# A change to a kernel

A Trainium2 kernel in Tile. Each change is traced through the code before it is run; then its result is given, and at the end why.

## The inputs

From the reference program:

~~~python
D_MODEL = 1024
BATCH = 1
SEQ = 256
DEPTH = 2
GRID_W = 64
MEM_LEN = 256
HEAD_DIM = 64
Q_BLOCK = 128
ROPE_THETA = 10000.0
LN_EPS = 1e-5
RMS_EPS = 1e-6
NA_HEADS = 4
NA_ROWS = 8
NA_COLS = 16
GQA_HEADS = 8
GQA_KV_HEADS = 2
GQA_GROUP = GQA_HEADS // GQA_KV_HEADS
MLA_HEADS = 4
MLA_Q_RANK = 256
MLA_KV_RANK = 128
MLA_NOPE = 64
MLA_ROPE = 32
MLA_V = 64
N_BRANCH = 3
A_WIDTH = NA_HEADS * HEAD_DIM
B_WIDTH = GQA_HEADS * HEAD_DIM
C_WIDTH = MLA_HEADS * MLA_V
IN_SPLITS = (A_WIDTH, A_WIDTH, A_WIDTH,
             B_WIDTH, GQA_KV_HEADS * HEAD_DIM, GQA_KV_HEADS * HEAD_DIM,
             MLA_Q_RANK, MLA_KV_RANK, MLA_ROPE,
             N_BRANCH * D_MODEL)
IN_COLS = sum(IN_SPLITS)
MEM_HEADS = 4
MEM_HEAD_DIM = D_MODEL // MEM_HEADS
D_FF = ((8 * D_MODEL // 3 + 127) // 128) * 128
N_EXPERTS = 8
TOP_K = 2
N_DENSE = (DEPTH + 1) // 2
N_MOE = DEPTH // 2
ALPHA = (2 * DEPTH) ** 0.25
BETA = (8 * DEPTH) ** -0.25
ATT_HEADS = D_MODEL // HEAD_DIM
MAX_REACH = 2048
def setup_inputs(seed=0):
    out = dict(first_inputs(seed))
    for name, value in second_inputs(seed + 1).items():
        if name != "x":
            out[name + "_2"] = value
    return out
def setup_inputs(seed=0):
    import zlib
    import numpy as np
    out = dict(_drawn_inputs(seed))
    spreads = {}
    factors = {'na_rpb': 2.83,
     'gqa_q_norm': 8.0,
     'gqa_k_norm': 8.0,
     'mla_q_norm': 4.377,
     'mla_kv_norm': 3.814,
     'ssm_a_re_2': 200.0,
     'ssm_glu_b_2': 8.0,
     'ssm_a_im_2': 30.76,
     'ssm_log_dt_2': 34.648,
     'ssm_b_re_2': 42.792,
     'ssm_b_im_2': 42.856,
     'ssm_c_re_2': 43.44,
     'ssm_c_im_2': 42.568}
    for name, (base, spread) in spreads.items():
        noise = np.random.default_rng([zlib.crc32(name.encode()), seed]).standard_normal(out[name].shape)
        drawn = base * np.exp(spread * noise) if base else spread * noise
        out[name] = jnp.asarray(drawn.astype(out[name].dtype))
    for name, factor in factors.items():
        out[name] = (out[name] * factor).astype(out[name].dtype)
    return out
~~~

## The kernel

This version passes the check below. Parts that the changes do not touch are left out, as marked.

~~~python
import math
from contextlib import ExitStack, contextmanager, nullcontext
import numpy as np
import concourse.bass as bass
import concourse.tile as tile
from concourse import mybir
from concourse.bass import ds, ts
F32 = mybir.dt.float32
F32R = mybir.dt.float32r
I32 = mybir.dt.int32
BF16 = mybir.dt.bfloat16
AF = mybir.ActivationFunctionType
# ... lines 13 to 15 left out
P = 128
T = 256
D = 1024
DEPTH = 2
ALPHA = (2 * DEPTH) ** 0.25
LN_EPS = 1e-5
RMS_EPS = 1e-6
D_FF = 2816
NE = 8
NEG = -1e30
RAW, WHL, LNF = 6, 4, 2
QB = "naqk"
# ... lines 28 to 35 stand in the diff
SPW = 4
EO = True
V0, V1, V2, V3 = (0, 512), (512, 512), (512, 256), (768, 256)
# ... lines 39 to 45 stand in the diff
XR, RR = 4, 2
ER, EX, EL, EY = 3, 1, 5, 24
EARLY = ([(0, i) for i in range(4, 9)] + [(ER, i) for i in range(5)] + [(EL, 0), (EL, 1)],
         [(EX, 16), (EX, 17), (0, EY)])
def AFF(nc):
    return nc.gpsimd
def ROTE(nc):
    return nc.vector
def NRM(nc):
    return nc.vector
HT = 128
# ... lines 57 to 64 left out
        self.at = [(x, k) for x in xs for k in range(x[0].shape[1])]
# ... lines 66 to 73 left out
class Net:
    def __init__(self, ctx, tc, I):
        self.tc, self.nc, self.I = tc, tc.nc, I
        nc = self.nc
        E = ctx.enter_context
        self.const = E(tc.tile_pool(name="const", bufs=1))
        self.rawpool, self.rawat = E(tc.tile_pool(name="raw", bufs=RAW)), dict(tag="raw")
        self.wh = E(tc.tile_pool(name="wh", bufs=WHL))
        self.wl = E(tc.tile_pool(name="wl", bufs=WHL))
        self.keep = E(tc.tile_pool(name="keep", bufs=1))
        self.act = None
        self.sm = E(tc.tile_pool(name="sm", bufs=2))
# ... lines 86 to 90 left out
        self.after = None
        self.step = None
        self.ring, self.ringat = None, -1
        self.cst = {}
        for n in ("ident", "pp"):
# ... lines 96 to 98 left out
        self.ident = self.cst["ident"]
        self.pp = self.cst["pp"]
    @contextmanager
    def phase(self, name):
        with self.tc.tile_pool(name=name, bufs=1, reuse_waits="tile") as p:
# ... lines 104 to 106 left out
    def mmps(self, name="ps", tag="ps"):
        return self.pm.tile([P, 512], F32, tag=tag, name=name, bufs={"ps": 3, "sc": 2, "pv": 1}[tag])
    def tps(self, name="tp"):
        return self.pt.tile([P, 512], F32, tag="tp", name=name)
    def bcast(self, row, n, tag, bufs=1):
        t = self.keep.tile([P, n], F32, tag=tag, name=tag, bufs=bufs)
        self.rowload(t, row)
        return t
    def rsqrt(self, out, var, n, eps, scale=1.0):
        v = self.nc.vector
        ve = self.sm.tile([P, n], F32, tag="rs_v", name="rs_v", bufs=3)
        t = self.sm.tile([P, n], F32, tag="rs_t", name="rs_t", bufs=3)
        v.tensor_scalar(ve, var, scale, eps, op0=ALU.mult, op1=ALU.add)
# ... lines 120 to 122 left out
        for _ in range(3):
# ... lines 124 to 130 left out
    def fetch(self, src, name="w"):
        k, n = src.shape
        raw = None
# ... lines 134 to 140 left out
        self.fetched = self.nc.sync.dma_start(raw, src.rearrange("(k p) c -> p k c", p=P))
        return raw
    def wtile(self, src, name="w"):
        nc = self.nc
        k, n = src.shape
        kb = k // P
        raw = self.ready.pop((src.tensor.name, src.offset), None)
        if raw is None:
            raw = self.fetch(src, name)
        self.turn += 1
        sub = nc.vector
        after = None
        if self.spare or self.share and self.turn % self.share == 0:
            sub, after = nc.gpsimd, self.after if self.spare else None
            self.spare = max(0, self.spare - 1)
        queue = self.tc.issue_after(after.ins) if after else nullcontext()
# ... lines 157 to 160 left out
        else:
            step = max(1, 1024 // n)
            parts = [(raw[:, a:min(kb, a + step)], a, min(kb, a + step)) for a in range(0, kb, step)]
        for r, a, b in parts:
            nc.scalar.copy(H[:, a:b], r)
            with queue:
                sub.tensor_tensor(L[:, a:b], r, H[:, a:b].bitcast(F32), op=ALU.subtract)
        return H, L
    def split(self, src, H, L, scale=None):
        nc = self.nc
        if scale is None:
            ins = nc.scalar.copy(H, src)
            nc.vector.tensor_tensor(L, src, H.bitcast(F32), op=ALU.subtract)
        else:
            ins = nc.scalar.activation(H, src, AF.Copy, scale=scale)
            nc.vector.scalar_tensor_tensor(L, src, scale, H.bitcast(F32), op0=ALU.mult, op1=ALU.subtract)
        return ins
    def mm3(self, ps, sH, sL, mH, mL, first, last, skip=False):
        mm = self.nc.tensor.matmul
        mm(ps, sH, mH, start=first, stop=False, skip_group_check=skip)
        mm(ps, sL, mH, start=False, stop=False, skip_group_check=skip)
        mm(ps, sH, mL, start=False, stop=last, skip_group_check=skip)
    def xT(self, kb, tag, bufs=1):
        pool = self.act
        if tag == "x":
            pool, bufs = self.keep, 2
# ... lines 187 to 189 left out
    def lin_tok(self, x, w, c0, n, evac, name="w", tag="ps", lag=False):
        xH, xL = x[0], x[1]
        kb = w.shape[0] // P
        steps = list(range(0, kb, 2))
        ps = [self.mmps(tag=tag) for _ in range(2)]
        tail = steps[-WHL:] if lag else []
        late = []
        def go(h, a, H, L):
            for k in range(a, min(kb, a + 2)):
                self.mm3(ps[h][:, :n], xH[:, k, ts(h, P)], xL[:, k, ts(h, P)], H[:, k - a], L[:, k - a],
                         k == 0, k == kb - 1)
        for a in steps:
            H, L = self.wtile(w[a * P:min(kb, a + 2) * P, c0:c0 + n], name)
            go(0, a, H, L)
            if a in tail:
                late.append((1, a, H, L))
            else:
                go(1, a, H, L)
        if lag:
            evac(0, ps[0][:, :n])
        for q in late:
            go(*q)
        for h in range(1 if lag else 0, 2):
            evac(h, ps[h][:, :n])
    def lin_tok_pair(self, x, w, evac):
        for c in range(2):
            self.lin_tok(x, w, 512 * c, 512, evac(c), name="wpo", tag=("ps", "sc")[c], lag=(c == 1))
    def lin_feat(self, x, w, c0, n, evac, name="w", tag="ps"):
        for c in range(0, n, 2 * P):
            ps = self.mmps(tag=tag)
            self.feat_mm(x, w, c0 + c, [ps[:, ts(i, T)] for i in range(2)], name, bank=True)
            for i in range(2):
                evac(c // P + i, ps[:, ts(i, T)])
    def feat_mm(self, x, w, c0, outs, name="w", bank=False):
        n = len(outs) - 1
        kb = w.shape[0] // P
        for a in range(0, kb, 4):
            b = min(kb, a + 4)
            H, L = self.wtile(w[a * P:b * P, c0:c0 + P * len(outs)], name)
# ... lines 229 to 232 left out
    def transpose_to(self, src, x, k0, half, nblk, gcol=None, bcol=None, scale=None):
        nc = self.nc
        xH, xL = x
        for a in range(0, nblk, 4):
            b = min(nblk, a + 4)
            tp = self.tps()
            for k in range(a, b):
                nc.tensor.transpose(tp[:, ts(k - a, P)], src[:, ts(k, P)], self.ident)
            dst = slice(k0 + a, k0 + b)
            hh, ll = xH[:, dst, ts(half, P)], xL[:, dst, ts(half, P)]
            src3 = tp[:, :(b - a) * P].rearrange("p (k t) -> p k t", t=P)
            if gcol is None:
                self.split(src3, hh, ll, scale)
# ... lines 246 to 248 left out
            else:
                for k in range(a, b):
                    g, o = gcol[:, k:k + 1], bcol[:, k:k + 1]
                    f = src3[:, k - a]
                    if a == 0:
                        nc.scalar.activation(f, f, AF.Identity, scale=g, bias=o)
# ... lines 255 to 260 left out
    def ln_stats(self, r, st=None):
        v = self.nc.vector
        mv = self.sm.tile([P, 2], F32, tag="ln_mv", name="ln_mv")
        rs = self.sm.tile([P, 1], F32, tag="ln_rs", name="ln_rs")
        nb = self.sm.tile([P, 1], F32, tag="ln_nb", name="ln_nb")
        if st is None:
            st = self.sm.tile([P, 2, 6], F32, tag="ln_st", name="ln_st")
# ... lines 268 to 272 left out
    def ln_scale(self, r, rs, nb):
        for c in range(2):
            self.nc.scalar.activation(r[:, ts(c, 512)], r[:, ts(c, 512)], AF.Identity, scale=rs, bias=nb)
    def layer_norm(self, r, idx, half, x):
        _, rs, nb = self.ln_stats(r)
# ... lines 278 to 285 left out
    def affine_now(self, rs, idx, hs):
        for c in range(2):
            sl = ts(c, 512)
            with self.tc.issue_after(self.fetched.ins):
                g = self.bcast(self.I["lng"][idx, sl], 512, "lngt")
                b = self.bcast(self.I["lnb"][idx, sl], 512, "lnbt")
# ... lines 292 to 294 left out
    def rowload(self, t, row):
        src = bass.AP(tensor=row.tensor, offset=row.offset, ap=[[0, P], [1, t.shape[-1]]])
        self.nc.sync.dma_start(t, src)
    def rtile(self):
        return self.keep.tile([P, D], F32, tag="rt", name="rt", bufs=2)
    def new_h(self):
        return [self.keep.tile([P, D], F32, tag=f"h{t}", name=f"h{t}", bufs=1) for t in range(2)]
    def embed(self):
# ... lines 303 to 305 left out
        rs = [self.rtile(), self.rtile()]
# ... lines 307 to 311 left out
    def residual_sum(self, x, w, mid=None):
        r = [self.rtile(), self.rtile()]
# ... lines 314 to 318 left out
        for c in range(2):
            self.lin_tok(x, w, c * 512, 512, evac(c), name="wres", lag=(c == 1))
# ... lines 321 to 331 left out
        ps = self.mmps("sc", "sc")
# ... lines 333 to 337 left out
    def att_probs(self, ps, scale, bias=None, pr=None):
        nc, v = self.nc, self.nc.vector
        if pr is None:
            pr = self.act.tile([P, 2, T], F32, tag="pr", name="pr", bufs=4)
        mx = self.sm.tile([P, 2], F32, tag="mx", name="mx", bufs=4)
        ng = self.sm.tile([P, 2], F32, tag="ng", name="ng", bufs=4)
        sm = self.sm.tile([P, 2], F32, tag="sm", name="sm", bufs=4)
        src = ps.rearrange("p (i k) -> p i k", k=T)
        if bias is not None:
            for i in range(2):
                v.tensor_tensor_reduce(pr[:, i], src[:, i], bias[:, i], scale, -3e38, op0=ALU.add, op1=ALU.max,
                                       accum_out=mx[:, i:i + 1])
            src, scale = pr, 1.0
        else:
            v.tensor_reduce(mx, src, axis=AX.X, op=ALU.max)
        v.tensor_scalar(ng, mx, -scale, None, op0=ALU.mult)
        for i in range(2):
            nc.scalar.activation(pr[:, i], src[:, i], AF.Exp, scale=scale, bias=ng[:, i:i + 1],
                                 accum_out=sm[:, i:i + 1])
        v.reciprocal(sm, sm)
        for i in range(2):
            NRM(nc).tensor_scalar(pr[:, i], pr[:, i], sm[:, i:i + 1], None, op0=ALU.mult)
        return pr
    def att_pT(self, pr, parts=None):
        nc = self.nc
        tp = self.tps()
        for t in range(2):
            for kb in range(2):
                nc.tensor.transpose(tp[:, kb * T + t * P:kb * T + t * P + P], pr[:, t, ts(kb, P)], self.ident)
        tp = tp.rearrange("p (k q) -> p k q", q=T)
        if parts:
            pT = [self.act.tile([P, 2, T], F32R, tag=n, name=n, bufs=4) for n in parts]
            self.split(tp, *pT)
        else:
            pT = self.act.tile([P, 2, T], F32, tag="pT", name="pT", bufs=4)
            nc.scalar.copy(pT, tp)
        return pT
    def att_pv(self, vs, pTs):
        ps = self.mmps("pv", "pv")
        for i in range(2):
            o = ps[64 * i:64 * i + 64, :T]
            for kb in range(2):
                self.nc.tensor.matmul(o, vs[i][kb], pTs[i][:, kb], start=kb == 0, stop=kb == 1, skip_group_check=True)
        return ps[:, :T]
    def rope(self, dst, src, cos, sin, half, tmp):
        v = self.nc.vector
        n = src.shape[1]
        c = cos.unsqueeze(1).to_broadcast([P, n, half])
        s = sin.unsqueeze(1).to_broadcast([P, n, half])
        a, b = src[:, :, :half], src[:, :, half:]
        t1, t2 = tmp[:, 0], tmp[:, 1]
        v.tensor_tensor(t1, a, s, op=ALU.mult)
        v.tensor_tensor(t2, b, s, op=ALU.mult)
        v.tensor_tensor(dst[:, :, :half], a, c, op=ALU.mult)
        v.tensor_tensor(dst[:, :, half:], b, c, op=ALU.mult)
        v.tensor_tensor(dst[:, :, :half], dst[:, :, :half], t2, op=ALU.subtract)
        v.tensor_tensor(dst[:, :, half:], dst[:, :, half:], t1, op=ALU.add)
# ... lines 395 to 399 left out
    def hybrid(self, x, l):
        nc, v, act = self.nc, self.nc.vector, self.act
        I = self.I
# ... lines 403 to 408 left out
        gn = self.sm.tile([P, 2, 64], F32, tag="gqan", name="gqan", bufs=1)
        for i, n in enumerate(("gqa_q_norm", "gqa_k_norm")):
            row = I[n][l]
            nc.sync.dma_start(gn[:, i], bass.AP(tensor=row.tensor, offset=row.offset, ap=[[0, P], [1, 64]]))
        z = [act.tile([P, 1440], F32, tag=f"z{t}", name=f"z{t}") for t in range(2)]
        def ev(c0, n):
            def f(t, ps):
                if n > 256:
                    nc.scalar.copy(z[t][:, c0:c0 + n // 2], ps[:, :n // 2])
                    nc.vector.tensor_copy(z[t][:, c0 + n // 2:c0 + n], ps[:, n // 2:])
                else:
                    nc.scalar.copy(z[t][:, c0:c0 + n], ps)
            return f
        self.lin_tok(x, w, 1536, 416, ev(1024, 416), name="wc")
        self.settle()
        cx = self.xT(3, "cx")
        for t in range(2):
            cz = z[t][:, 1024:1408]
            ss = self.sm.tile([P, 2], F32, tag="css", name="css")
            rr = self.sm.tile([P, 2], F32, tag="crr", name="crr")
            sq = act.tile([P, 256], F32, tag="scrA", name="csq")
            nc.scalar.activation(sq, cz[:, :256], AF.Square, scale=1.0 / 16, accum_out=ss[:, 0:1])
            nc.scalar.activation(sq[:, :128], cz[:, 256:], AF.Square, scale=128 ** -0.5, accum_out=ss[:, 1:2])
# ... lines 432 to 436 left out
        qkT = act.tile([P, 4, T], F32, tag="naqk", name="naqk")
        self.lin_feat(x, w, 0, 512, lambda b, ps: nc.scalar.mul(qkT[:, b], ps, 0.125 if b < 2 else 1.0), name="wna")
# ... lines 439 to 441 left out
        def ev_q(t, ps):
            nc.scalar.copy(qc[t], ps.rearrange("p (h d) -> p h d", d=96))
        def ev_kv(t, ps):
            p4 = ps.rearrange("p (h c d) -> p h c d", c=2, d=64)
            nc.scalar.copy(kc[t][:, :, :64], p4[:, :, 0])
            nc.vector.tensor_copy(vc[t], p4[:, :, 1])
        self.lin_tok((cx[0][:, :2], cx[1][:, :2]), I["mla_w_uq"][l], 0, 384, ev_q, name="wuq")
        self.lin_tok((cx[0][:, 2:], cx[1][:, 2:]), I["mla_w_ukv"][l], 0, 512, ev_kv, name="wukv")
        qcT = act.tile([96, 4, T], F32, tag="qcT", name="qcT")
        kcT = act.tile([96, 4, T], F32, tag="kcT", name="kcT")
        for t in range(2):
            tmp = act.tile([P, 2, 5, 16], F32, tag="scrC", name="ctmp")
# ... lines 454 to 457 left out
            for src, dst in ((qc[t], qcT), (kc[t], kcT)):
                tp = self.tps()
# ... lines 460 to 462 left out
        self.lin_tok(x, w, 512, 512, ev(0, 512), name="wb")
        self.lin_tok(x, w, 1024, 512, ev(512, 512), name="wb")
        yT = self.xT(8, "x")
        def attend(pairs, y0, scale, bias=None):
            def finish(b, hs, pTs):
                o = self.att_pv([vv for _, _, vv in hs], pTs)
                self.split(o, yT[0][:, y0 + b], yT[1][:, y0 + b])
            for b, hs in enumerate(pairs):
                pTs = []
                for i, (q, k, _) in enumerate(hs):
                    pr = None
                    if bias is not None:
                        pr = act.tile([P, 2, T], F32, tag="pr", name="nab", bufs=4)
                        nc.sync.dma_start(pr, bias[2 * b + i].rearrange("(t q) k -> q t k", q=P))
                    pTs.append(self.att_pT(self.att_probs(self.att_scores([q], [k]), scale, pr, pr)))
                finish(b, hs, pTs)
# ... lines 479 to 482 left out
        na = [[(qkT[64 * i:64 * i + 64, b], qkT[64 * i:64 * i + 64, 2 + b], hv(za, 2 * b + i)) for i in range(2)]
# ... lines 484 to 487 left out
        for t in range(2):
            qk = z[t][:, 256:896].rearrange("p (h d) -> p h d", d=64)
            sq = act.tile([P, 10, 64], F32, tag="scrA", name="gsq")
            ss = self.sm.tile([P, 10], F32, tag="gss", name="gss")
            rr = self.sm.tile([P, 10], F32, tag="grr", name="grr")
            nc.scalar.activation(sq, qk, AF.Square)
            v.tensor_reduce(ss, sq, axis=AX.X, op=ALU.add)
            self.rsqrt(rr, ss, 10, RMS_EPS, 1.0 / 64)
            v.tensor_tensor(sq, qk, rr.unsqueeze(2).to_broadcast([P, 10, 64]), op=ALU.mult)
            v.tensor_tensor(sq[:, :8], sq[:, :8], gn[:, 0:1].to_broadcast([P, 8, 64]), op=ALU.mult)
            v.tensor_tensor(sq[:, 8:], sq[:, 8:], gn[:, 1:2].to_broadcast([P, 2, 64]), op=ALU.mult)
            qr = qk
            tmp = act.tile([P, 2, 10, 32], F32, tag="scrC", name="gtmp")
            self.rope(qr, sq, cosb[:, t], sinb[:, t], 32, tmp)
            tp = self.tps()
            for b in range(4):
                nc.tensor.transpose(tp[:, ts(b, P)], qr[:, 2 * b:2 * b + 2, :].rearrange("p h d -> p (h d)"), self.ident)
            nc.scalar.copy(qb[:, :, ts(t, P)], tp.rearrange("p (b q) -> p b q", q=P))
            tp = self.tps()
            nc.tensor.transpose(tp[:, :P], qr[:, 8:10, :].rearrange("p h d -> p (h d)"), self.ident)
            nc.scalar.copy(kb[:, ts(t, P)], tp[:, :P])
# ... lines 509 to 516 left out
        def gates(br, c):
            for t in range(2):
                gt[br, c, t] = act.tile([P, 512], F32, tag=f"gt{t}", name=f"gt{t}", bufs=3)
            self.lin_tok(x, w, 1952 + 1024 * br + 512 * c, 512,
                         lambda t, ps: nc.scalar.activation(gt[br, c, t], ps, AF.Tanh, scale=0.5), name="wg")
        def project(br, nm, k0, kn, c):
# ... lines 523 to 529 left out
            self.lin_tok((yT[0][:, k0:k0 + kn], yT[1][:, k0:k0 + kn]), I[nm][l], 512 * c, 512, ev_p, name="wp")
        branches = (("w_proj_a", 0, 2), ("w_proj_b", 2, 4), ("w_proj_c", 6, 2))
        todo = [(br, c) for br in BRO for c in range(2)]
        def more(n):
            for _ in range(n):
# ... lines 535 to 537 left out
        mg.extend((self.rtile(), self.rtile()))
        for br in BRO:
# ... lines 540 to 542 left out
            for c in range(2):
                project(br, nm, k0, kn, c)
                if br == BRO[2]:
                    for t in range(2):
                        self.transpose_to(mg[t][:, ts(c, 512)], mx, 4 * c, t, 4, scale=0.5)
                more(1)
        return mx
    def mem_x(self, tag):
        x = self.xT(8, tag)
        self.mem = self.act
        m = self.act.tile([P, 2, D], F32, tag="mraw", name="mraw")
# ... lines 554 to 563 left out
    def memory_v(self, l, memx, c0, n):
        if c0 == 0:
            self.vm = [self.act.tile([P, 2, D], F32R, tag="vm" + q, name="vm" + q) for q in "hl"]
        vm = self.vm
        self.lin_tok(memx, self.I["mem_wkv"][l], D + c0, n,
                     lambda t, ps: self.split(ps, *(a[:, t, c0:c0 + n] for a in vm)), name="wmv")
# ... lines 570 to 577 left out
    def memory_attention(self, x, l, memx):
        nc, act = self.nc, self.act
        I = self.I
        self.fill(memx, l, FILL[l][0], SP[0])
        q = [self.mem.tile([P, 8, T], F32R, tag="mraw", name="qmh"), act.tile([P, 8, T], F32R, tag="qml", name="qml")]
        self.lin_feat(x, I["mem_wq"][l], 0, D, lambda b, ps: self.split(ps, q[0][:, b], q[1][:, b]), name="wmq")
        self.settle()
        yT = self.xT(8, "x")
        pTs = []
        for h in range(4):
# ... lines 588 to 593 left out
            pTs.append(self.att_pT(self.att_probs(ps, 1.0 / 16), ("pTh", "pTl")))
        self.fill(memx, l, FILL[l][1])
        for h in range(4):
            ps = self.mmps("pv", "pv")
            for j in range(2):
                for kb in range(2):
                    vs = [a[:, kb, h * 256 + j * P:h * 256 + j * P + P] for a in self.vm]
                    self.mm3(ps[:, ts(j, T)], *vs, pTs[h][0][:, kb], pTs[h][1][:, kb], kb == 0, kb == 1)
            self.split(ps.rearrange("p (j q) -> p j q", q=T), yT[0][:, 2 * h:2 * h + 2], yT[1][:, 2 * h:2 * h + 2])
        return yT
    def ffn(self, x, l):
# ... lines 605 to 607 left out
        for c in range(11):
# ... lines 609 to 611 left out
            for j, ps in enumerate(pss):
                s = self.sm.tile([P, T], F32, tag="sil", name="sil", bufs=2)
# ... lines 614 to 619 left out
    def moe_setup(self, idx):
# ... lines 621 to 631 left out
        for i, c in enumerate((C_LNG, C_LNB)):
            col = self.pp[:, c + 8 * idx:c + 8 * idx + 8].unsqueeze(2).to_broadcast([P, 8, NE])
            v.tensor_tensor(self.rgb[:, :, i], rr, col, op=ALU.mult)
        ps = self.mmps("rsum", "pv")
# ... lines 636 to 640 left out
    def prefetch(self, part):
        nc, act = self.nc, self.act
        if part == 0:
# ... lines 644 to 649 left out
            room += [[self.keep.tile([P, 512], F32, tag=n, name="early") for n in ("lngt", "lnbt")]]
            room += [[self.sm.tile([P, 512], F32, tag="lnf", name="early", bufs=LNF) for _ in range(2)]]
# ... lines 652 to 654 left out
        at = [(c + d, a) for c in range(0, 2560, 512) for d in (0, D_FF) for a in range(0, 8, 2)]
        for (e, i), t in zip(EARLY[part], room):
            c0, a = at[i]
            src = self.I["moe_w_gu"][0, e][a * P:(a + 2) * P, c0:c0 + 512]
            if isinstance(t, list):
                t = [u.unsqueeze(1) for u in t]
                for k in range(2):
                    nc.sync.dma_start(t[k][:, 0], src[k * P:k * P + P])
            else:
                t = t.rearrange("p (k c) -> p k c", k=2)
                nc.sync.dma_start(t, src.rearrange("(k p) c -> p k c", p=P))
            self.ready[src.tensor.name, src.offset] = t
    def logits(self, r, c):
# ... lines 668 to 672 left out
        for t in range(2):
# ... lines 674 to 676 left out
            tp = self.tps()
            for k in range(4):
                nc.tensor.transpose(tp[:, ts(k, P)], r[t][:, ts(a + k, P)], self.ident)
            nc.scalar.copy(f[:, a:a + 4], tp.rearrange("p (k q) -> p k q", q=P))
# ... lines 681 to 684 left out
    def route(self, r):
# ... lines 686 to 693 left out
        for t in range(2):
            rs, nb = self.stats[t]
            c = self.sm.tile([P, NE], F32, tag="rlc", name="rlc")
# ... lines 697 to 701 left out
        other, own = lg.unsqueeze(2).to_broadcast(s4), lg.unsqueeze(3).to_broadcast(s4)
# ... lines 703 to 705 left out
        v.tensor_tensor(c3, c3, self.cst["tri"].unsqueeze(1).to_broadcast([P, 2, 2 * NE * NE]), op=ALU.mult)
# ... lines 707 to 712 left out
        ps = self.mmps("pos", "pv")
        up, on = self.cst["upper16"], self.cst["ones16"]
# ... lines 715 to 725 left out
    def gates(self):
# ... lines 727 to 732 left out
        v.tensor_tensor(self.gate, lg, mx.unsqueeze(2).to_broadcast(sh), op=ALU.subtract)
# ... lines 734 to 737 left out
        v.tensor_tensor(self.gate, self.gate, mx.unsqueeze(2).to_broadcast(sh), op=ALU.mult)
# ... lines 739 to 746 left out
    def experts(self, acc, base, pairs):
# ... lines 748 to 753 left out
        for e0 in pairs:
# ... lines 755 to 759 left out
            for f in range(8):
                ps = self.tps("xg")
# ... lines 762 to 768 left out
                nc.scalar.activation(o, o, AF.Identity, scale=self.gcol[:, f:f + 1], bias=self.bcol[:, f:f + 1])
# ... lines 770 to 773 left out
    def expert(self, e, xg, pt, acc, first):
# ... lines 775 to 777 left out
        tp = self.tps("pT")
        ptf = pt.bitcast(F32)
        for t in range(2):
            nc.tensor.transpose(tp[:, ts(t, P)], ptf[:, t], self.ident)
        for t in range(2):
            mm(tp[:, 256:257], ptf[:, t], self.gate[:, t, e:e + 1], start=(t == 0), stop=(t == 1))
        ps_ = act.tile([P, 2, P], F32R, tag="pslot", name="pslot", bufs=2)
        nc.scalar.copy(ps_, tp[:, :256].rearrange("p (t s) -> p t s", s=P))
        gs = self.sm.tile([P, 1], F32, tag="gslot", name="gslot", bufs=2)
        v.tensor_copy(gs, tp[:, 256:257])
        hid = [act.tile([P, 22, P], F32R, tag=f"eh{q}", name=f"eh{q}") for q in "hl"]
        for c in range(6):
            n = min(512, D_FF - 512 * c)
            pa, pg = self.mmps("ea"), self.mmps("eg", "sc")
            for ps, c0 in ((pa, 512 * c), (pg, D_FF + 512 * c)):
                for a in range(0, 8, 2):
                    H, L = self.wtile(wgu[a * P:(a + 2) * P, c0:c0 + n], "we")
# ... lines 795 to 802 left out
            if self.step and e in SSMAT and c in SSMC:
                self.step(ins)
            tp = self.tps("eT")
            nb = n // P
            for k in range(nb):
                nc.tensor.transpose(tp[:, ts(k, P)], s[:, ts(k, P)], self.ident)
            self.split(tp[:, :n].rearrange("p (k t) -> p k t", t=P), hid[0][:, 4 * c:4 * c + nb],
                       hid[1][:, 4 * c:4 * c + nb])
        py = [self.mmps("ey"), self.mmps("ey", "sc")]
# ... lines 812 to 828 left out
    def moe(self, x, w, idx, between, after):
# ... lines 830 to 836 left out
        hs = [self.keep.tile([P, 2, D], F32R, tag="x" + q, name="hs" + q, bufs=2) for q in "hl"]
# ... lines 838 to 844 left out
        self.slots = self.pick(self.pos, 0)
# ... lines 846 to 855 left out
        more = [t[:, 4 * i:4 * i + 4].rearrange("p (k a) t -> p k (a t)", a=2)
                for t in (self.keep.tile([P, 8, T], F32, tag="x" + q, name="more", bufs=2) for q in "hl")
                for i in range(2)]
        own = [lambda: None] * RAW
        self.ring = own + [lambda t=t: t for t in more[:XR]]
        self.ring += [lambda: self.rtile().rearrange("p (k c) -> p k c", c=512)] * RR
        self.share = MSHARE
        self.spare, self.after = SPARE, last
        steps = between()
        self.step = lambda ins: self.behind(ins, steps)
        self.experts(acc, 0, range(0, NE, 2))
        for _ in steps:
            pass
        self.share, self.step, self.after, self.ring = 0, None, None, None
        self.accst = [act.tile([P, 2, 6], F32, name=f"accst{t}") for t in range(2)]
# ... lines 871 to 878 stand in the diff
            main = self.rawpool, self.rawat
            self.rawpool, self.rawat = self.keep, dict(tag="rt", bufs=2)
            self.experts(acc, P, range(0, NE, 2))
            for t in range(2):
                self.ln_sums(acc[t], self.accst[t])
            self.rawpool, self.rawat = main
        self.ready.update(ahead)
    def behind(self, ins, steps):
        with self.tc.issue_after(ins.ins):
            next(steps, None)
    def moe_norm(self, idx, l):
        nc, v, act = self.nc, self.nc.vector, self.act
        g, b = (act.tile([P, D], F32, tag=f"xg{q}", name=f"xg{q}", bufs=3) for q in "hl")
# ... lines 892 to 898 left out
        for t in range(2):
            _, rs, nb = self.ln_stats(self.h[t], self.accst[t])
# ... lines 901 to 906 left out
    def rms_scale(self, tmp, after):
        nc, v, act = self.nc, self.nc.vector, self.act
        one = act.tile([P, P], F32, tag=tmp[0], name="rone", bufs=tmp[1])
        nc.gpsimd.memset(one, 1.0)
        ss = self.sm.tile([P, 2], F32, tag="pn_s", name="pn_s")
        rs = act.tile([P, 2], F32, name="pn_r")
        for t in range(2):
            with self.tc.issue_after(after.ins):
                nc.scalar.activation(self.rtile(), self.h[t], AF.Square, accum_out=ss[:, t:t + 1])
        self.rsqrt(rs, ss, 2, RMS_EPS, 1.0 / D)
        ps = self.tps("row")
        for t in range(2):
            dg = act.tile([P, P], F32, tag=tmp[0], name="rdg", bufs=tmp[1])
            v.tensor_scalar(dg, self.ident, rs[:, t:t + 1], None, op0=ALU.mult)
            nc.tensor.matmul(ps[:, ts(t, P)], one, dg, start=True, stop=True)
        row = act.tile([P, T], F32, name="rrow")
        nc.scalar.copy(row, ps[:, :T])
        return rs, row
    def post_norm(self, x, w, l, out=None):
        nc, v = self.nc, self.nc.vector
        gg = [self.bcast(self.I["post_norm_2"][l, ts(c, 512)], 512, n) for c, n in enumerate(("lngt", "lnbt"))]
        y = [self.rtile(), self.rtile()]
        ss = [self.sm.tile([P, 2], F32, tag="po_s", name="po_s") for t in range(2)]
        def ev(c):
            def f(t, ps):
                j = self.sm.tile([P, 512], F32, tag="lnf", name="sqj", bufs=LNF)
# ... lines 933 to 937 left out
                rs = self.sm.tile([P, 1], F32, tag="po_r", name="po_r")
                self.rsqrt(rs, ss[t][:, 0:1], 1, RMS_EPS, 1.0 / D)
# ... lines 940 to 975 left out
    def ssm_prepare(self):
        nc, v, act = self.nc, self.nc.vector, self.act
        I = self.I
# ... lines 979 to 1028 left out
        re, im, ct, t1 = small("ss_re"), small("ss_im"), small("ss_ct"), small("ss_t1")
        v.scalar_tensor_tensor(im, sn, 2.0, cs, op0=ALU.mult, op1=ALU.mult)
        v.scalar_tensor_tensor(ct, sn, -2.0, sn, op0=ALU.mult, op1=ALU.mult)
        v.scalar_tensor_tensor(re, ct, 1.0, em, op0=ALU.add, op1=ALU.mult)
        tt(re, re, ct, ALU.add)
# ... lines 1034 to 1037 left out
        tt(t1, ai, ai, ALU.mult)
        tt(nr, nr, t1, ALU.add)
        v.reciprocal(nr, nr)
        tt(kr, re, ar, ALU.mult)
        tt(t1, im, ai, ALU.mult)
        tt(kr, kr, t1, ALU.add)
        tt(kr, kr, nr, ALU.mult)
        tt(ki, im, ar, ALU.mult)
        tt(t1, re, ai, ALU.mult)
        tt(ki, ki, t1, ALU.subtract)
        tt(ki, ki, nr, ALU.mult)
        self.cmat = rot.tile([P, 2, 16, 32], F32, tag="ssck", name="ssck")
        for p0 in range(0, 16, 8):
            yield
            q8 = slice(p0, p0 + 8)
            B = [P, 8, 32]
            krb, kib = (a[:, q8].unsqueeze(2).to_broadcast(B) for a in (kr, ki))
            cm = [act.tile(B, F32, tag=f"ssc{i}", name=f"ssc{i}") for i in range(2)]
            t5 = act.tile(B, F32, tag="ssct", name="ssct")
            for i in range(2):
                nc.sync.dma_start(cm[i], I["ssm_c"][:, i, q8])
            c0, c1 = self.cmat[:, 0, q8], self.cmat[:, 1, q8]
            tt(c0, cm[0], krb, ALU.mult)
            tt(t5, cm[1], kib, ALU.mult)
            tt(c0, c0, t5, ALU.subtract)
            tt(t5, cm[0], kib, ALU.mult)
            tt(c1, cm[1], krb, ALU.mult)
            v.scalar_tensor_tensor(c1, c1, -1.0, t5, op0=ALU.mult, op1=ALU.subtract)
        W = HT + 1
# ... lines 1067 to 1069 left out
        for q4 in range(0, 16, 2):
            yield
            B = [P, 2, W]
            it = iot.unsqueeze(1).to_broadcast(B)
            phb, plb = (a[:, q4:q4 + 2].unsqueeze(2).to_broadcast(B) for a in (ph, pl))
            f = act.tile(B, F32, tag="ssc0", name="ssf")
            g = act.tile(B, F32, tag="ssc1", name="ssg")
            rv = ROTE(nc)
            rt = lambda o, a, b, op: rv.tensor_tensor(o, a, b, op=op)
            rt(f, it, phb, ALU.mult)
            rv.tensor_scalar(g, f, m, -m, op0=ALU.add, op1=ALU.add)
            rt(f, f, g, ALU.subtract)
            rt(g, it, plb, ALU.mult)
            rt(f, f, g, ALU.add)
            for j, off in ((1, 0.0), (0, 0.25)):
# ... lines 1085 to 1087 left out
                rt(g, f, g, ALU.subtract)
                rv.tensor_scalar(g, g, 0.4999999, -0.4999999, op0=ALU.min, op1=ALU.max)
                nc.scalar.activation(self.rot[:, j, q4:q4 + 2], g, AF.Sin, scale=2 * math.pi)
        self.nsin = rot.tile([P, 16], F32, name="nsin")
        v.tensor_scalar(self.nsin, self.rot[:, 1, :, HT], -1.0, None, op0=ALU.mult)
    def ssm(self, u):
        nc, v, act = self.nc, self.nc.vector, self.act
        mm = nc.tensor.matmul
        NH = T // HT
        B = [P, 2 * NH, HT]
        zs = []
        for po in range(4):
            del zs[:]
            for pq in range(4):
# ... lines 1102 to 1107 left out
                c = self.rot[:, 0, p, :HT].unsqueeze(1).to_broadcast(B)
                s = self.rot[:, 1, p, :HT].unsqueeze(1).to_broadcast(B)
                m1 = act.tile([P, 2, T], F32, tag="sm1", name="sm1", bufs=5)
                q = [act.tile([P, 2, T], F32, tag="sm2", name="sm2", bufs=4) for _ in range(2)]
# ... lines 1112 to 1117 left out
                v.tensor_tensor(z[:, 1], z[:, 1], q[0][:, 0], op=ALU.subtract)
                r = self.decay[:, p:p + 1].to_broadcast([P, HT])
                init = [0.0, 0.0]
                for h in range(NH):
                    if h:
                        ini = self.sm.tile([P, 2], F32, tag="sini", name="sini")
# ... lines 1124 to 1135 left out
                v.tensor_tensor(m1[:, 0], z[:, 0], q[1][:, 1], op=ALU.subtract)
# ... lines 1137 to 1144 left out
                       start=(j == 0), stop=(j == 1), skip_group_check=True, tile_position=(0, 32 * pq))
            y = u[:, po]
            v.scalar_tensor_tensor(y, y, self.pp[:, C_D + po:C_D + po + 1], ps[:, :T], op0=ALU.mult, op1=ALU.add)
            t2 = self.sm.tile([P, T], F32, tag="sil", name="sg", bufs=2)
            nc.scalar.activation(t2, y, AF.Square)
            v.tensor_scalar(t2, t2, 0.044715, 1.0, op0=ALU.mult, op1=ALU.add)
            v.tensor_tensor(t2, t2, y, op=ALU.mult)
            nc.scalar.activation(t2, t2, AF.Tanh, scale=math.sqrt(2 / math.pi))
            v.scalar_tensor_tensor(y, t2, 1.0, y, op0=ALU.add, op1=ALU.mult)
# ... lines 1154 to 1162 stand in the diff
        nc.tensor.matmul(ps[:, :P], q[:, :P], k[:, :P], start=True, stop=True)
        nc.tensor.matmul(ps[:, P:3 * P], q[:, P:], k, start=True, stop=True)
        mx, ng, sm = (self.sm.tile([P, 2], F32, tag=n, name=n, bufs=4) for n in ("mx", "ng", "sm"))
        cols = [slice(0, P), slice(P, 3 * P)]
        parts = [pr[:, c] for c in cols]
        for i, c in enumerate(cols):
            v.tensor_tensor_reduce(pr[:, c], ps[:, c], bias[:, c], scale, -3e38, op0=ALU.add, op1=ALU.max,
                                   accum_out=mx[:, i:i + 1])
        v.tensor_scalar(ng, mx, -1.0, None, op0=ALU.mult)
        for i, a in enumerate(parts):
            nc.scalar.activation(a, a, AF.Exp, bias=ng[:, i:i + 1], accum_out=sm[:, i:i + 1])
        v.reciprocal(sm, sm)
        for i, a in enumerate(parts):
            nc.scalar.activation(a, a, AF.Copy, scale=sm[:, i:i + 1])
        return pr
    def causal_pT(self, pr):
        pT = self.epool.tile([P, 3 * P], F32, tag="pT", name="pT", bufs=4)
        tp = self.tps()
        for i in range(3):
            self.nc.tensor.transpose(tp[:, ts(i, P)], pr[:, ts(i, P)], self.ident)
        self.nc.scalar.copy(pT, tp[:, :3 * P])
        return pT
    def causal_pv(self, vs, pTs):
        ps = self.mmps("pv", "pv")
        mm = self.nc.tensor.matmul
        for i in range(2):
            o = ps[64 * i:64 * i + 64, :T]
            mm(o, vs[i][0], pTs[i][:, :T], start=True, stop=False, skip_group_check=True)
            mm(o[:, P:], vs[i][1], pTs[i][:, T:], start=False, stop=True, skip_group_check=True)
        return ps[:, :T]
    def even(self, x):
        nc, v, act = self.nc, self.nc.vector, self.act
        I = self.I
        w = I["even_w_in_2"][0]
        self.epool = act
        rs, row = self.rms_scale(("pT", 4), self.evacuated)
        re = self.load_tok("rope_e", pool=act)
        bias = act.tile([P, 3 * P], F32, name="dil_bias")
        nc.sync.dma_start(bias, I["dil_bias"])
        y = act.tile([P, 4, T], F32, tag="su", name="su")
        qkT = [act.tile([P, 8, T], F32, tag=n, name=n) for n in ("eqT", "ekT")]
        vv = act.tile([P, 2, D], F32, tag="ev", name="ev")
        gs = act.tile([P, 4, T], F32, tag="egs", name="egs")
        mx = self.xT(8, "x")
# ... lines 1207 to 1234 stand in the diff
                                for i in range(2)], pTs)
            m = self.sm.tile([P, T], F32, tag="sil", name="sil", bufs=2)
            (nc.gpsimd if PGA else v).tensor_tensor(m, o, ga[b], op=ALU.mult)
            self.split(m, mx[0][:, b], mx[1][:, b], 0.5)
        self.share, self.spare = ESHARE, 4
        with self.phase("ssm"):
            self.bmat = self.act.tile([P, 4, 2, P], F32, tag="ssb", name="ssb")
            nc.sync.dma_start(self.bmat, I["ssm_b"])
            pairs = self.ssm(y)
            def step(n):
                for _ in range(n):
# ... lines 1246 to 1269 stand in the diff
            smx = self.xT(4, "smx")
            gx = self.xT(4, "sgx")
            for b in range(0, 4, GXW):
                self.split(y[:, b:b + GXW], gx[0][:, b:b + GXW], gx[1][:, b:b + GXW], 0.5)
            hb = self.sm.tile([P, 4], F32, tag="ghb", name="ghb", bufs=1)
            v.tensor_scalar(hb, self.pp[:, C_GB:C_GB + 4], 0.5, None, op0=ALU.mult)
            def glu(b, ps):
                s = self.sm.tile([P, T], F32, tag="sil", name="sil", bufs=2)
                nc.scalar.activation(s, ps, AF.Tanh, scale=0.5, bias=hb[:, b:b + 1])
# ... lines 1279 to 1285 stand in the diff
            self.post_norm(Cat(mx, smx), I["even_w_out_2"][0], 0)
    def odd(self, x, out):
        nc, v, act = self.nc, self.nc.vector, self.act
        I = self.I
        w = I["odd_w_in_2"][0]
        inv = act.tile([P, 4, 16], F32, name="invc")
        nc.sync.dma_start(inv, I["inv_count"])
        self.spare, self.share = SP[3], OSHARE
        rs, row = self.rms_scale(("pn", 5), self.evacuated)
        mixed = self.xT(16, "hid")
        Z = 16
        g2 = nc.gpsimd
        def pool(b, ps):
# ... lines 1299 to 1302 left out
            v.tensor_tensor(u[:, Z:], ps, row, op=ALU.mult)
            cur, sh = u, 1
            while sh < win:
                nx = act.tile([P, Z + T], F32, tag="pn", name="pn", bufs=5)
                lo = Z - (win - 2 * sh)
                (g2 if sh in OPOOL else v).tensor_tensor(nx[:, lo:], cur[:, lo:], cur[:, lo - sh:Z + T - sh], op=ALU.add)
                cur, sh = nx, 2 * sh
            m = self.sm.tile([P, T], F32, tag="sil", name="pmx", bufs=2)
            v.scalar_tensor_tensor(m, cur[:, Z:], 1.0 / win, u[:, Z:], op0=ALU.mult, op1=ALU.subtract)
            v.tensor_tensor(m[:, :win], cur[:, Z:Z + win], inv[:, g, :win], op=ALU.mult)
            v.tensor_tensor(m[:, :win], m[:, :win], u[:, Z:Z + win], op=ALU.subtract)
# ... lines 1314 to 1316 left out
        self.lin_feat(x, w, 2048, 2048, lambda b, ps: self.silu2(gs[:, b], ps, row), name="wog")
        yx = self.xT(16, "oy")
        for g in range(4):
            def ev(b, ps, g=g):
                b = 4 * g + b
                s = self.sm.tile([P, T], F32, tag="sil", name="sil", bufs=2)
# ... lines 1323 to 1328 left out
    def run(self, out):
        I = self.I
        with self.phase("kv") as self.kvp:
# ... lines 1332 to 1335 left out
            for l in range(DEPTH):
                with self.phase(f"hyb{l}"):
                    x = self.hybrid(x, l)
                with self.phase(f"mem{l}"):
                    memx = self.mem_x("mem")
                    self.spare = SPW
                    x = self.residual(x, I["w_out"][l], 1 + 3 * l)
                    self.spare = 0
                    with self.phase("matt"):
                        x = self.memory_attention(x, l, memx)
                    if l == 0:
                        x = self.residual(x, I["mem_wo"][l], 2)
                        self.fill(memx, 1, FILL[2][0], SP[1])
                        with self.phase("ffn"):
                            x = self.ffn(x, l)
                        self.fill(memx, 1, FILL[2][1], SP[2])
# ... lines 1352 to 1358 stand in the diff
        with self.phase("odd"):
            self.odd(self.pre_norm(1), out)
def tile_kernel(tc, I, out):
    with ExitStack() as ctx:
        Net(ctx, tc, I).run(out)
def layout(inputs):
    f = np.float32
    a = {n: np.ascontiguousarray(v) for n, v in inputs.items()}
    I = {n: a[n] for n in (
        "w_in", "gqa_q_norm", "gqa_k_norm", "mla_w_uq", "mla_w_ukv", "w_proj_a", "w_proj_b", "w_proj_c", "w_out",
        "mem_wq", "mem_wkv", "mem_wo", "ffn_w_gu", "ffn_w_down", "moe_router", "moe_w_gu", "moe_w_down",
# ... lines 1370 to 1376 left out
    lng = np.concatenate([a["emb_ln_g"][None], a["ln_g"].reshape(6, D)])
    lnb = np.concatenate([a["emb_ln_b"][None], a["ln_b"].reshape(6, D)])
# ... lines 1379 to 1383 left out
    c0 = np.clip(c - 8, 0, 48)
    ok = (c[None, :] >= c0[:, None]) & (c[None, :] < c0[:, None] + 16)
# ... lines 1386 to 1413 left out
    mult = (dl <= 128).astype(int) + (dl % 4 == 0) + (dl % 16 == 0)
    mult = np.where(dl >= 0, mult, 0)
# ... lines 1416 to 1418 left out
    I["inv_count"] = np.broadcast_to(
        np.stack([1.0 / np.minimum(tt_ + 1, w) for w in (2, 4, 8, 16)]).astype(f), (P, 4, 16)).copy()
    I["ident"] = np.eye(P, dtype=f)
# ... lines 1422 to 1425 left out
    I["tri"] = np.broadcast_to(tri.reshape(-1), (P, 2 * NE * NE)).copy()
    I["iota128"] = np.broadcast_to(np.arange(P, dtype=f), (P, P)).copy()
    I["iota256"] = np.broadcast_to(np.arange(T, dtype=f), (P, T)).copy()
    return {n: np.ascontiguousarray(v) for n, v in I.items()}
def kernel(**inputs):
# ... lines 1431 to 1434 left out
    arrays, I = {}, {}
    for n, v in layout(inputs).items():
        arrays[f"in_{n}_dram"] = v
        I[n] = nc.dram_tensor(f"in_{n}_dram", v.shape, mybir.dt.from_np(v.dtype), kind="ExternalInput").ap()
    out = nc.dram_tensor("out_0_dram", (1, T, D), F32, kind="ExternalOutput").ap()
# ... lines 1440 to 1443 left out
~~~

## The check

Each version is built for the chip and then run in the instruction-level simulator with its race detector on. The run must end, and the outputs must be finite and agree with the reference within bounds. A version can fail by a data race, a semaphore race, a deadlock, NaN or inf, wrong values, a read of memory that it has not written, or a refusal by the build. The simulator fills memory that was never written with NaN and refuses most reads of bytes that still belong to an earlier tile. Tile gives a tile its slot at its first write; tiles of one tag take their slots in the order in which the code first writes them, while other ready work may be reordered; a deadlock over slots is found when the kernel is built.

## Change 1, to the kernel above

~~~diff
--- before.py
+++ after.py
@@ -28,8 +28,7 @@
 MSHARE, ESHARE, GSHARE = 0, 1, 2
 OSHARE = 0
 PGA = False
-PSIL = False
-ESTEP = (2, 2, 2, 1, 6)
+ESTEP = (2, (2, 2, 2, 2, 2, 1), 6)
 OPOOL = (1, 4)
 SPARE = 0
 BRO = (0, 1, 2)
@@ -39,7 +38,6 @@
 START = (0, 1, 2, 3)
 FILL = (((V0, V2), (V3,)), ((V0, V2), (V3,)), ((0, 1), (2, 3)))
 GXW = 1
-GSAT = (4, 5)
 SP = (4, 4, 4, 6)
 SSMAT = (1, 2, 3, 4, 5, 6, 7)
 SSMC = (1, 4)
@@ -871,8 +869,7 @@
         for t in range(2):
             self.ln_sums(acc[t], self.accst[t])
         ahead = {}
-        for w, c0, a in after[:RAW]:
-            src = w[a * P:(a + 2) * P, c0:c0 + 512]
+        for src in after:
             ahead[src.tensor.name, src.offset] = self.fetch(src, "we")
         n = nc.values_load(self.cmax[0:1, 0:1], min_val=0, max_val=T)
         with self.tc.If(n > P):
@@ -1154,9 +1151,9 @@
             yield
     def silu2(self, dst, ps, row):
         s = self.sm.tile([P, T], F32, tag="sil", name="sil", bufs=2)
-        (self.nc.gpsimd if PSIL else self.nc.vector).tensor_tensor(dst, ps, row, op=ALU.mult)
-        self.nc.scalar.activation(s, dst, AF.Tanh, scale=0.5)
-        self.nc.vector.scalar_tensor_tensor(dst, s, 1.0, dst, op0=ALU.add, op1=ALU.mult)
+        self.nc.vector.tensor_tensor(ps, ps, row, op=ALU.mult)
+        self.nc.scalar.activation(s, ps, AF.Tanh, scale=0.5)
+        self.nc.vector.scalar_tensor_tensor(dst, s, 1.0, ps, op0=ALU.add, op1=ALU.mult)
     def causal_probs(self, pr, q, k, scale, bias):
         nc, v = self.nc, self.nc.vector
         ps = self.mmps("sc", "sc")
@@ -1207,28 +1204,34 @@
         ga = {}
         def scaled(dst):
             return lambda t, ps: nc.scalar.activation(dst(t), ps, AF.Copy, scale=rs[:, t:t + 1])
-        def qk(i, between):
-            z = [self.rtile(), self.rtile()]
-            for c in range(2):
-                self.lin_tok(x, w, D * i + 512 * c, 512, scaled(lambda t: z[t][:, ts(c, 512)]), name="weq")
-                between[c]()
+        def qk(i, c):
+            z = self.rtile().rearrange("p (t c) -> p t c", t=2)
+            self.lin_tok(x, w, D * i + 512 * c, 512, scaled(lambda t: z[:, t]), name="weq")
+            h4 = z.rearrange("p t (h d) -> p t h d", d=64)
+            B = [P, 2, 8, 8]
+            co, si = (re[:, :, 8 * j:8 * j + 8].unsqueeze(2).to_broadcast(B) for j in range(2))
+            t1, t2 = (act.tile(B, F32, tag="etmp", name="etmp", bufs=2) for _ in range(2))
+            lo, hi = h4[:, :, :, :8], h4[:, :, :, 8:16]
+            for o, p, q, op in ((t1, lo, si, ALU.mult), (t2, hi, si, ALU.mult), (lo, lo, co, ALU.mult),
+                                (hi, hi, co, ALU.mult), (lo, lo, t2, ALU.subtract), (hi, hi, t1, ALU.add)):
+                v.tensor_tensor(o, p, q, op=op)
             for t in range(2):
-                h3 = z[t].rearrange("p (h d) -> p h d", d=64)
-                tmp = act.tile([P, 2, 16, 8], F32, tag="etmp", name="etmp")
-                self.rope(h3[:, :, :16], h3[:, :, :16], re[:, t, :8], re[:, t, 8:], 8, tmp)
-                for a in range(0, 8, 4):
-                    tp = self.tps()
-                    for b in range(4):
-                        nc.tensor.transpose(tp[:, ts(b, P)], z[t][:, ts(a + b, P)], self.ident)
-                    nc.scalar.copy(qkT[i][:, a:a + 4, ts(t, P)], tp.rearrange("p (b q) -> p b q", q=P))
+                tp = self.tps()
+                for b in range(4):
+                    nc.tensor.transpose(tp[:, ts(b, P)], z[:, t, ts(b, P)], self.ident)
+                nc.scalar.copy(qkT[i][:, 4 * c:4 * c + 4, ts(t, P)], tp.rearrange("p (b q) -> p b q", q=P))
+        def values(c):
+            self.lin_tok(x, w, 2 * D + 512 * c, 512, scaled(lambda t: vv[:, t, ts(c, 512)]), name="wev")
         def gate(b, ps):
             ga[b] = act.tile([P, T], F32, tag="ega", name="ega", bufs=2)
             self.silu2(ga[b], ps, row)
         def attend(b):
-            pr = self.rtile()
-            pTs = [self.causal_pT(self.causal_probs(pr[:, 512 * i:512 * i + 3 * P],
-                                                    *(a[64 * i:64 * i + 64, b] for a in qkT), 0.125, bias))
-                   for i in range(2)]
+            if b % 2:
+                prs = [self.sm.tile([P, 512], F32, tag="lnf", name="epr", bufs=LNF) for i in range(2)]
+            else:
+                prs = [self.keep.tile([P, 512], F32, tag=n, name="epr") for n in ("lngt", "lnbt")]
+            pTs = [self.causal_pT(self.causal_probs(prs[i][:, :3 * P], *(a[64 * i:64 * i + 64, b] for a in qkT),
+                                                    0.125, bias)) for i in range(2)]
             if b % 2 == 0:
                 self.lin_feat(x, w, 3072 + P * b, 256, lambda i, ps: gate(b + i, ps), name="wega")
             o = self.causal_pv([[vv[:, t, 64 * (2 * b + i):64 * (2 * b + i) + 64] for t in range(2)]
@@ -1246,24 +1249,19 @@
                     next(pairs, None)
             def state():
                 self.lin_feat(x, w, 4096, 512, lambda b, ps: v.tensor_tensor(y[:, b], ps, row, op=ALU.mult), name="weu")
-            qk(0, [state, lambda: step(ESTEP[0])])
-            qk(1, [lambda: step(ESTEP[0])] * 2)
-            for c in range(2):
-                self.lin_tok(x, w, 2 * D + 512 * c, 512, scaled(lambda t: vv[:, t, ts(c, 512)]), name="wev")
-                step(ESTEP[1])
             def gate_s(i):
                 self.lin_feat(x, w, 4608 + 256 * i, 256, lambda b, ps: self.silu2(gs[:, 2 * i + b], ps, row),
                               name="wegs")
-            for i in range(2):
-                if GSAT[i] < 0:
-                    gate_s(i)
-            step(ESTEP[2])
-            for b in range(ESTEP[4]):
+            state()
+            for job in (lambda: qk(0, 0), lambda: qk(1, 0), lambda: values(0)):
+                job()
+                step(ESTEP[0])
+            late = [lambda: qk(0, 1), lambda: qk(1, 1), lambda: values(1), lambda: gate_s(0), lambda: gate_s(1)]
+            for b in range(ESTEP[2]):
                 attend(b)
-                for i in range(2):
-                    if GSAT[i] == b:
-                        gate_s(i)
-                step(ESTEP[3])
+                for job in late[b:b + 1]:
+                    job()
+                step(ESTEP[1][b])
             step(16)
         self.share = GSHARE
         with self.phase("glu"):
@@ -1279,7 +1277,7 @@
                 v.scalar_tensor_tensor(s, s, 1.0, y[:, b], op0=ALU.add, op1=ALU.mult)
                 v.tensor_tensor(s, s, gs[:, b], op=ALU.mult)
                 self.split(s, smx[0][:, b], smx[1][:, b], 0.125)
-            for b in range(ESTEP[4], 8):
+            for b in range(ESTEP[2], 8):
                 attend(b)
             self.lin_feat(gx, I["ssm_glu_w_2"][0], 0, 512, glu, name="wglu")
             self.share = 0
@@ -1352,7 +1350,9 @@
         with self.phase("rot") as self.rotp:
             with self.phase("moe"):
                 w = I["even_w_in_2"][0]
-                self.moe(x, I["mem_wo"][1], 5, self.ssm_prepare, [(w, c, a) for c in (0, 512) for a in range(0, 8, 2)])
+                self.moe(x, I["mem_wo"][1], 5, self.ssm_prepare,
+                         [w[a * P:(a + 4) * P, c:c + 256] for c in (4096, 4352) for a in (0, 4)]
+                         + [w[a * P:(a + 2) * P, 0:512] for a in (0, 2)])
                 x = self.moe_norm(6, 0)
             with self.phase("even"):
                 self.even(x)
~~~

### Trace

1. The diff, hunk by hunk.
- Constants: `PSIL` and `GSAT` go; `ESTEP` becomes `(2, (2,2,2,2,2,1), 6)`.
- `moe`: the read-ahead loop takes ready-made `src` slices instead of `(w, c0, a)[:RAW]`; tag `raw`, 6 slots.
- `silu2`: the product with `row` goes back into the PSUM `ps`; Tanh and the last op read it there.
- `qk(i, c)`: one `rt` tile viewed as [P,2,512], rope inlined on 4-D views, `etmp` [P,2,8,8] with two slots; writes `qkT[i][:, 4c:4c+4]`. `values(c)` writes half of `vv`.
- `attend`: scores go to `lngt`/`lnbt` (even b) or two `lnf` (odd b), no longer `rt`.
- Schedule: `state` first, then half of q, k, v; `late` jobs between attends.
- glu loop starts at `ESTEP[2]`; `run` passes six slices.

2. Leftover names. `ESTEP[2]` is 6 in both `range(ESTEP[2])` and `range(ESTEP[2], 8)`, so attends 0 to 7 each run once. `ESTEP[1][b]` is read for b = 0..5 and has six entries. The printed uses of `PSIL` and `GSAT` are all edited away. Closed.

3. Read-ahead keys. Does each of the six fetches meet a consumer with the same shape? `state` calls `lin_feat(x, w, 4096, 512, ...)`; `c` runs 0, 256, and `feat_mm` takes `a` = 0, 4 with `w[a * P:b * P, c0:c0 + P * len(outs)]`, two outs, thus 512x256 slices at columns 4096 and 4352. The list has `w[a*P:(a+4)*P, c:c+256]` for the same four. Key is `(src.tensor.name, src.offset)`: equal. Then `qk(0, 0)` calls `lin_tok(x, w, 0, 512)`, steps 0, 2, 4, 6, first two being `w[0:256, 0:512]` and `w[256:512, 0:512]`: the last two entries. Raw views are [P,4,256] and [P,2,512], both 1024 elements, as `wtile` wants. Consumption order equals fetch order, so the third `qk` fetch finds a slot freed by the first `state` block. Six fetches equal `RAW` = 6, so none must wait for a consumer that stands after the `If`. `self.ring` is set to None before them, so the ring does not divert them. No duplicate key lingers in `ready`.

4. `silu2` legality. `tensor_tensor(ps, ps, row)`: one PSUM input, one SBUF input, fp32 output to PSUM. The Trainium skill's PSUM page lets VectorE write 4-byte types to PSUM and allows at most one PSUM tensor input; here there is one. Last op: `s` is SBUF, `ps` PSUM, again one. Arithmetic: (tanh(u/2)+1)*u, same as before. Is the other half of the bank endangered? `lin_feat` holds both blocks in one bank, 256 columns each; `evac(0)` has VectorE and ScalarE on it, then `evac(1)` the same. Accesses of different engines within the one tile are serialised by Tile per bank, which keeps off the collision that the page warns of. The evacuations are after both accumulation groups in program order; the tile's next occupant waits for its release. The `odd` caller gets the same tile kind.

5. `qk` values. For c=1: `z` = [P,2,512], eight heads of 64. `lin_tok` evacuates `t`=0 and 1 into `z[:, t]`, [P,512] each, so all 1024 columns are written before the rope. `h4` is [P,2,8,64]; `lo`, `hi` are [P,2,8,8]. `re[:, :, 0:8]` is cosine and `8:16` sine as the removed call `re[:, t, :8], re[:, t, 8:]` had it; broadcasting gives [P,2,8,8]. Order: t1 = lo*s, t2 = hi*s, lo*=c, hi*=c, lo-=t2, hi+=t1. Both products precede the overwrites, so the rotation is right. Exact in-place aliases are same element to same element. Three free dims per operand: is that too many? The skill's scalar-operand page describes three 3-D patterns for this instruction, and `route` already builds broadcasts to `s4`, with later lines left out; `lo`'s t and h steps (512, 64, with 8 heads) also merge. No sign of a refusal.

6. Transposes. For t, b: `z[:, t, ts(b,P)]` is two heads, placed at `qkT[i][:, 4c+b, ts(t,P)]`. Head pair 4c+b is what `attend(4c+b)` reads through `a[64*i:64*i+64, b]`. c=0 fills blocks 0..3, c=1 fills 4..7.

7. Is anything read before it is written? `attend(0)`..`attend(3)` need blocks 0..3 and `vv` columns up to 64*8 = 512: `qk(0,0)`, `qk(1,0)`, `values(0)` precede. After b=0 comes `qk(0,1)`, after 1 `qk(1,1)`, after 2 `values(1)`, after 3 and 4 the two `gate_s`. `attend(4)` reads block 4 and columns 512 to 639, all written by then. b=5: `late[5:6]` is empty. `gs` is complete before `glu`. `ga` for b, b+1 is made in even b with two slots; at b=2 both earlier ones have had their last reader in program order.

8. SSM generator. `ssm(y)` runs nothing until `next`; `state()` stands before the first `step`, so `u[:, po]` holds written data. Steps asked: 6 + 11 + 16; `next(pairs, None)` tolerates exhaustion, and `ssm` has four `po` rounds with four inner `pq`. The yield lines are partly left out, but the final `step(16)` remains. A tile held across a yield sits beside attend and linear jobs, and those take and release `ps`, `sc`, `pv`, `tp` within each job.

9. Slots. Could `lngt`, `lnbt` or `lnf` close a cycle? In `attend(0)`, `lngt` is written by the first `causal_probs` (its reduce output), read by exp, copy and three transposes, then free; `lnbt` likewise. `attend(2)` comes after those reads. `attend(1)` takes two of `LNF` = 2 `lnf` slots. `post_norm` loads `lngt`/`lnbt` after `attend(7)`. Each earlier user finishes without needing a later one. Only 384 of 512 columns are written and only 384 read. `rt`: one live tile per `qk` against two slots. `etmp`: t1, t2 fill two slots and the next call waits on their last reads.

10. Space: `etmp` was 256 floats in one slot, now 128 in two; the other tags keep their shapes. No growth.

11. Weighing. No fault was met. The riskiest new access is `attend(4)`'s read of `qkT` block 4 and the upper half of `vv`, which `late[b:b+1]` closes by placing the three producers after attends 0 to 2. The in-place PSUM write in `silu2` comes next, closed by its single PSUM input. Remaining doubt lies in left-out yield and operand lines. The forecast is that the version passes.

Verdict before the run: it passes the check (chance of passing: 88 in 100).

### Result

The version passed the check. It also gave the right result on a Trainium2 chip.

## Why change 1 passed

A near version deadlocked:

~~~text
DeadlockException: Deadlock detected!
Tile weu_r_24867 (needed by I-24868, InstDMACopy from kernel.py::139) is waiting for a slot of tag 'raw' of pool 'raw' (bufs=6); all of that tag's slots are held by we_r_16754, we_r_16756, we_r_16758, we_r_16760, we_r_16762, we_r_16764.
If the tiles on a line above must be live at the same time, raise bufs= for their tag or give some of them another tag.
  line 1439, in kernel: with tile.TileContext(nc, schedule_with_timeline_sim=True) as tc:
~~~

From that version to this one:

~~~diff
--- before.py
+++ after.py
@@ -870,6 +870,5 @@
             self.ln_sums(acc[t], self.accst[t])
         ahead = {}
-        for w, c0, a in after[:RAW]:
-            src = w[a * P:(a + 2) * P, c0:c0 + 512]
+        for src in after:
             ahead[src.tensor.name, src.offset] = self.fetch(src, "we")
         n = nc.values_load(self.cmax[0:1, 0:1], min_val=0, max_val=T)
@@ -1352,5 +1351,7 @@
             with self.phase("moe"):
                 w = I["even_w_in_2"][0]
-                self.moe(x, I["mem_wo"][1], 5, self.ssm_prepare, [(w, c, a) for c in (0, 512) for a in range(0, 8, 2)])
+                self.moe(x, I["mem_wo"][1], 5, self.ssm_prepare,
+                         [w[a * P:(a + 4) * P, c:c + 256] for c in (4096, 4352) for a in (0, 4)]
+                         + [w[a * P:(a + 2) * P, 0:512] for a in (0, 2)])
                 x = self.moe_norm(6, 0)
             with self.phase("even"):
~~~

The place that could most easily break is the `raw` ring. `moe` fetches six tiles ahead, `RAW = 6`, and keeps them through `self.ready.update(ahead)`; each is given up only when `wtile` pops its key and reads it.

This version calls `state()` before any `qk`, so the first weights needed are columns 4096 and 4352. The list `[w[a * P:(a + 4) * P, c:c + 256] for c in (4096, 4352) for a in (0, 4)]` followed by two `0:512` slices follows that order, and `feat_mm` forms the same offsets. `state()` therefore pops four held tiles and frees slots before the third step of `qk(0, 0)` fetches afresh.

The near version fetched columns 0 (four slices) and 512 (two), cut by `after[:RAW]`. Its `state()` found no key, so `fetch` asked for `weu_r_24867`, while `we_r_16754` to `we_r_16764` held all six slots. Their readers, `qk(0, 0)` and `qk(0, 1)`, come after `state()` in the code.

The rule: tiles of one tag take slots in code order, and a held tile frees its slot only after its last access, here its reader. It comes from Tile's slot order and the code; the message confirms it.

The trace in hindsight. The forecast was right. Step 3 decided it: it matched all six keys and shapes with their consumers and compared the six fetches with `RAW`. The near version's message confirms that this was the live risk, though step 11 ranked `attend(4)` and the in-place PSUM write above it.

Recounted: 2 x 512 = 4 x 256 = 1024 elements per tile; 3 x 2 = 6 and 5 x 2 + 1 = 11 steps; `etmp` 256 floats before, 2 x 128 now; `attend(4)` reads `vv` columns 512 to 639. 

Step 5 leaned partly on left-out lines for operand dimensions, and step 8 on left-out yields. The pass settles both doubts for this build, and the correct chip run covers the PSUM write of step 4.

To carry over. When a schedule change moves a weight consumer ahead of others, check that tiles fetched ahead into a full tag are listed in the new order of consumption, with the same offset and shape as each consumer forms. A held tile whose reader comes after a fresh fetch of that tag can deadlock the build.
